# A change to a kernel

A Trainium2 kernel in raw Bass. Each change is traced through the code before it is run; then its result is given, and at the end why.

## The inputs

From the reference program:

~~~python
D_MODEL = 1024
BATCH = 1
SEQ = 512
DEPTH = 1
HEAD_DIM = 64
N_ATTN_HEADS = 8
N_DELTA_HEADS = 8
ATTN_WIDTH = N_ATTN_HEADS * HEAD_DIM
DELTA_WIDTH = N_DELTA_HEADS * HEAD_DIM
MIX_WIDTH = ATTN_WIDTH + DELTA_WIDTH
DILATED_BRANCHES = ((128, 1), (512, 4), (2048, 16))
PAD_UNIT = 2048
N_BUCKETS = 32
MAX_DISTANCE = 2048
CONV_WIDTH = 4
CHUNK = 64
D_FF = (8 * D_MODEL + 3 * 256 - 1) // (3 * 256) * 256
IN_WIDTH = 3 * ATTN_WIDTH + 4 * DELTA_WIDTH + 2 * N_DELTA_HEADS
EPS = 1e-6
NEG_INF = -1e30
DEPTH_2 = 2
CTX_LEN = 256
GRID_W = 64
N_MOD = 9
GROUP_W = 256
MIX_W = 4 * GROUP_W
FNET_HEADS = 4
FNET_HD = GROUP_W // FNET_HEADS
MLA_HEADS = 4
QK_NOPE = 64
QK_ROPE = 32
AXIS_ROPE = QK_ROPE // 2
V_HD = 64
Q_RANK = 192
KV_RANK = 128
ROPE_BASE = 10000.0
Q_BLOCK = 128
SGU_HEADS = 4
SGU_HD = GROUP_W // SGU_HEADS
SGU_CHUNK = 128
POOL_WINDOWS = (2, 4, 8, 16)
POOL_GROUPS = len(POOL_WINDOWS)
POOL_HD = GROUP_W // POOL_GROUPS
D_FF_2 = 2816
OFF_F = 0
def setup_inputs(seed=0):
    out = dict(first_inputs(seed))
    for name, value in second_inputs(seed + 1).items():
        if name != "x":
            out[name + "_2"] = value
    return out
def setup_inputs(seed=0):
    import zlib
    import numpy as np
    out = dict(_drawn_inputs(seed))
    spreads = {}
    factors = {'norm_attn_g': 3.919,
     'rel_bias': 2.96,
     'delta_norm_g': 7.399,
     'norm_ffn_g': 4.03,
     'ctx_2': 8.0,
     'c_ctx_2': 2.881,
     'g_q_2': 8.0,
     'w_uq_2': 2.883,
     'g_kv_2': 8.0,
     'g_sgu_2': 3.536,
     'b_sgu_2': 3.76,
     's_pool_2': 2.739,
     'g_ffn2_2': 2.702}
    for name, (base, spread) in spreads.items():
        noise = np.random.default_rng([zlib.crc32(name.encode()), seed]).standard_normal(out[name].shape)
        drawn = base * np.exp(spread * noise) if base else spread * noise
        out[name] = jnp.asarray(drawn.astype(out[name].dtype))
    for name, factor in factors.items():
        out[name] = (out[name] * factor).astype(out[name].dtype)
    return out
~~~

## The kernel

This version passes the check below. Parts that the changes do not touch are left out, as marked.

~~~python
from contextlib import ExitStack
import math
import numpy as np
import concourse.bass as bass
from concourse import mybir
F32 = mybir.dt.float32
F32R = mybir.dt.float32r
ALU = mybir.AluOpType
ACT = mybir.ActivationFunctionType
AX_X = mybir.AxisListType.X
P = 128
D = 1024
KT = D // P
SEQ = 512
CTX = 256
HD = 64
# ... lines 17 to 19 left out
N_BUCKETS, MAX_DISTANCE = 32, 2048
# ... lines 21 to 25 left out
HEADS2 = 4
Q_RANK, KV_RANK, ROPE = 192, 128, 32
GW = 256
# ... lines 29 to 31 left out
SKEW = 640
def shape_constants():
# ... lines 34 to 39 left out
    same = e // CHUNK == t // CHUNK
# ... lines 41 to 62 left out
    count = (d <= 128).astype(int) + (d % 4 == 0) + (d % 16 == 0)
    seen = (d >= 0) & (count > 0) & (np.arange(SKEW) < 639)
# ... lines 65 to 70 left out
    for name, length in (("main", SEQ), ("ctx", CTX)):
        a = 2 * np.pi / length * (np.arange(length)[:, None] * np.arange(length)[None, :] % length)
        norm = 1 / math.sqrt(length * HD)
        both = np.stack([np.cos(a) * norm, np.sin(a) * norm], 1)
        both = both.reshape(length // P, P, 2, length).transpose(1, 2, 0, 3)
# ... lines 76 to 78 left out
        for w in (2, 4, 8, 16):
            lo, hi = np.clip(t - w // 2, 0, length), np.clip(t - w // 2 + w, 0, length)
            inv.append(np.tile((1 / (hi - lo)).astype(np.float32), (HD, 1)))
# ... lines 82 to 87 left out
    c["rope"] = np.tile(np.stack([np.cos(ang), np.sin(ang)], 1), (4, 1, 1)).astype(np.float32)
    turn = np.zeros((P, P), np.float32)
# ... lines 90 to 97 left out
class Lane:
    def __init__(self, sem):
        self.sem, self.count, self.steps = sem, 0, []
    def do(self, emit, after=()):
        self.count += 1
        self.steps.append((marks(after), emit, self.sem, 1))
        return (self.sem, self.count)
    def play(self, engine):
        seen = {}
        for waits, emit, sem, amount in self.steps:
# ... lines 108 to 112 left out
            if last is not None:
                last.then_inc(sem, amount)
# ... lines 115 to 120 left out
class Counter:
    def __init__(self, sem):
        self.sem, self.count = sem, 0
class Bank:
    def __init__(self, ap):
        self.ap, self.taken, self.last = ap, False, ()
# ... lines 127 to 131 left out
        self.last, self.taken = after, False
# ... lines 133 to 135 left out
    def next(self):
        b = self.banks[self.n % len(self.banks)]
        self.n += 1
        while self.skip and b.taken and any(not x.taken for x in self.banks):
            b = self.banks[self.n % len(self.banks)]
            self.n += 1
        assert not b.taken, "taken again before its readers were queued"
        b.taken = True
        return b
class Part:
    def __init__(self, name, tokens, h, hn, col):
        self.name, self.T, self.h, self.hn, self.col = name, tokens, h, hn, col
        self.h_ready, self.hn_ready, self.hn_free = (), (), ()
        self.unfinished, self.squares, self.mean_ready, self.mean, self.mean_free = False, (), None, None, ()
class Program:
    def __init__(self, nc, ctx, inp, const, out, debug, plan):
        self.nc, self.inp, self.const, self.out, self.debug = nc, inp, const, out, debug
        self.ctx = ctx
        sem = lambda n: ctx.enter_context(nc.semaphore(n))
        self.pe, self.act, self.dve, self.pool, self.sp = (
            Lane(sem(n)) for n in ("pe_done", "act_done", "dve_done", "pool_done", "sp_unused"))
        self.stage_sems = [Counter(sem(f"stage{i}_landed")) for i in range(STAGES)]
        self.misc_sems = [Counter(sem(f"misc{i}_landed")) for i in range(24)]
        self.misc_n = 0
        self.out_landed = Counter(sem("out_landed"))
        self.at, self.names = 16512, 0
# ... lines 162 to 186 left out
        self.mix = Turn([Bank(psum[:, i, :]) for i in range(4, 8)], skip=True)
# ... lines 188 to 193 left out
        self.temps = Turn([Bank(self.tmp[:, i, :]) for i in range(4)], skip=True)
        self.dram_writes = []
        self.skew = nc.dram_tensor("skew", (HEADS1, P * SKEW), F32, kind="Internal").ap()
# ... lines 197 to 203 left out
    def area(self, name, n):
        return self.place(name, [P, n])[:, :]
    def halves(self, name, tiles, T):
        return [self.place(f"{name}_{part}", [P, tiles, T], F32R) for part in ("high", "low")]
    def everything(self):
        return [(l.sem, l.count) for l in (self.pe, self.act, self.dve, self.pool) if l.count] + \
            [(c.sem, c.count) for c in self.misc_sems if c.count]
    def dma(self, lane, out, in_, after=(), counter=None):
# ... lines 212 to 214 left out
        before = [(counter.sem, counter.count)] if counter.count else []
        counter.count += 16
        lane.steps.append((marks([after, before]), lambda e: e.dma_start(out, in_), counter.sem, 16))
        return (counter.sem, counter.count)
    def mm(self, out, pairs, after=(), close=True, open_=True):
        def emit(e):
            for i, (a, b) in enumerate(pairs):
                last = e.matmul(out, a, b, start=open_ and i == 0, stop=close and i == len(pairs) - 1)
            return last
        return self.pe.do(emit, after)
    def transposes(self, triples, after=()):
        def emit(e):
# ... lines 227 to 230 left out
    def v(self, name, *args, after=(), lane=None, **kw):
        table = {
            "tt": lambda e: e.tensor_tensor(*args, **kw), "ts": lambda e: e.tensor_scalar(*args, **kw),
            "stt": lambda e: e.scalar_tensor_tensor(*args, **kw), "copy": lambda e: e.tensor_copy(*args),
            "recip": lambda e: e.reciprocal(*args), "max": lambda e: e.reduce_max(*args, AX_X),
            "sum": lambda e: e.reduce_sum(*args, AX_X), "set": lambda e: e.memset(*args),
            "ttr": lambda e: e.tensor_tensor_reduce(*args, **kw),
            "scan": lambda e: e.tensor_tensor_scan(*args, **kw)}
        return (lane or self.dve).do(table[name], after)
    def a(self, out, in_, func, after=(), **kw):
        return self.act.do(lambda e: e.activation(out, in_, func, **kw), after)
    def bring(self, n):
# ... lines 243 to 246 left out
        landed = self.dma(self.sp, raw.rearrange("p (k n) -> p k n", k=nk),
# ... lines 248 to 251 left out
        slot = self.slots.next()
# ... lines 253 to 255 left out
        stage.free = [m]
# ... lines 257 to 279 left out
    def pieces(self, sources):
        stage = self.stages.next()
        counter = self.stage_sems[(self.stages.n - 1) % STAGES]
        before = [(counter.sem, counter.count)] if counter.count else []
        views = []
        for at, kp, nk, cols, src in sources:
            view = stage.ap[0:kp, at:at + nk * cols].rearrange("p (k n) -> p k n", k=nk)
            dst = view if len(src.shape) == 3 else view.rearrange("p k (h n) -> p k h n", h=src.shape[2])
            for k in range(nk):
                counter.count += 16
                self.sp.steps.append((marks([stage.free, before]), lambda e, d=dst[:, k], s=src[:, k]: e.dma_start(d, s),
                                      counter.sem, 16))
            views.append(view)
        return stage, views, (counter.sem, counter.count)
    def products(self, out, blocks, x, i0, after, first=True, last=True, cols=slice(None), each=None):
# ... lines 295 to 303 left out
        return done if each else self.mm(out, pairs, after, open_=first, close=last)
# ... lines 305 to 307 left out
    def linear(self, w, n_k, c0, width, parts, take, tile=P, background=True, middle=False):
        for at in range(0, width, tile):
            cols = min(tile, width - at)
            held = {}
            for k in range(0, n_k, KT):
                nk = min(KT, n_k - k)
                slot, view, ready = self.weights(w, k * P, nk, c0 + at, cols)
# ... lines 315 to 345 left out
    def mean_square_root(self, tiles, T, ones, scale, after, rows=P):
        bank = self.mix.next()
# ... lines 348 to 357 left out
    def square(self, part, k, ready, total=None):
        T = part.T
# ... lines 360 to 369 left out
        t.free = [m]
# ... lines 371 to 377 left out
        bank = self.mix.next()
        total = part.mean[:, 0:part.T]
        done = self.mm(bank.ap[:, 0:part.T], [(self.ones[:], total)], [part.squares, bank.free])
        part.mean_ready = self.v("ts", total, bank.ap[:, 0:part.T], 1.0 / D, EPS, ALU.mult, ALU.add, after=[done])
        bank.free = [part.mean_ready]
# ... lines 383 to 387 left out
        ready, part.mean_ready = part.mean_ready, None
# ... lines 389 to 396 left out
        bank.free = [m]
# ... lines 398 to 400 left out
    def modulated_norm(self, part, gain, shift, after=()):
        T = part.T
        self.bring_two()
        rinv, ready, t = self.residual_root(part)
        high, low = part.hn
        held, part.hn_ready = [], []
        for k in range(KT + 2):
            if k < KT:
# ... lines 409 to 411 left out
                if k % 2:
                    m = self.v("ts", xs, xs, gain[:, k, :], shift[:, k:k + 1], ALU.mult, ALU.add, after=[m, after],
                               lane=self.pool)
# ... lines 415 to 418 left out
            if k >= 2:
                x, xs, m = held[k - 2]
                m = self.v("tt", low[:, k - 2, :], xs, high[:, k - 2, :].bitcast(F32), ALU.subtract, after=[m],
                           lane=self.pool if k % 2 else None)
                x.free = [m]
                part.hn_ready.append(m)
        t.free = [m]
    def swiglu(self, parts, hidden, w_a, a0, w_b, b0, w_down, gate, hidden_free, meanwhile=None):
        for first, tiles in GROUPS:
# ... lines 428 to 464 left out
            for f in range(KT):
                slot, view, ready = self.weights(w_down, first * P, tiles, f * P)
# ... lines 467 to 480 left out
    def modulation(self, w, j, mod, vectors, ready, bias):
        stage, view, landed = self.weights(w, 0, KT, j * P, split=False)
        part = self.partials.next()
        m = [(), ()]
        both = len(vectors) == 2
# ... lines 486 to 493 left out
        stage.free = m
        def finish():
            bank = self.mix.next()
            def emit(e):
                for n in range(2):
                    at = n if both else 0
# ... lines 500 to 522 left out
        t.free = [m]
        return m
    def setup(self):
# ... lines 526 to 529 left out
        self.at = self.phase_base
# ... lines 531 to 567 left out
        bank = self.mix.next()
# ... lines 569 to 571 left out
        bank.free = [m]
# ... lines 573 to 584 left out
        self.main = Part("main", SEQ, self.h_main, None, 0)
        self.side = Part("ctx", CTX, self.h_ctx, None, 1)
        self.main.own_mean, self.side.own_mean = self.mean_main, self.mean_ctx
        for part, src in ((self.main, i["x"][0]), (self.side, i["ctx_2"][0])):
            nt = part.T // P
            x = self.area("tokens", nt * D).rearrange("p (a n) -> p a n", a=nt)
            landed = self.dma(sp, x, src.rearrange("(a p) n -> p a n", p=P))
# ... lines 592 to 608 left out
    def dump(self, name, ap, after):
        if name in self.debug:
            self.dram_writes.append(self.dma(self.sp, self.debug[name], ap, after=[after, self.everything()]))
            for lane in (self.pe, self.act, self.dve, self.pool, self.sp):
                lane.steps.append((marks(self.dram_writes[-1]), lambda e: None, None, 0))
    def distance_bias(self):
        table = self.area("table", SKEW)[0:N_BUCKETS + 1]
        relb = self.area("rel_bias", HEADS1)[0:N_BUCKETS + 1]
        wide = self.area("rel_wide", HEADS1 * P)[0:N_BUCKETS + 1].rearrange("p (h n) -> p h n", n=P)
        rows = [self.area("distances", SKEW) for _ in range(2)]
        table_ready = self.dma(self.sp, table, self.const["distance"])
        one = self.v("set", relb, 1.0, lane=self.pool)
# ... lines 621 to 623 left out
        free, self.skewed = [(), ()], []
# ... lines 625 to 637 left out
    def dilated_attention(self, gates_read, QA, KA, VA, Y, ready):
        E = Turn([Bank(self.area("bias", SEQ)) for _ in range(2)])
# ... lines 640 to 644 left out
        def scores(h, qt):
            k, po, n, c = h // 2, HD * (h % 2), (qt + 1) * P, 4 * h + qt
            if qt == 0:
                e = E.next()
                src = bass.AP(self.skew.tensor, h * P * SKEW + 127, [[SKEW - 1, P], [1, SEQ]])
# ... lines 650 to 667 left out
        def values(late):
            h, qt, s, sc, m, pt = late
            k, po, n = h // 2, HD * (h % 2), (qt + 1) * P
# ... lines 671 to 680 left out
            def emit(e):
# ... lines 682 to 700 left out
        bank = self.mix.next()
# ... lines 702 to 708 left out
        bank.free = [m]
# ... lines 710 to 717 left out
    def first_block(self):
        i, main, mod = self.inp, self.main, self.mod1
        self.at = self.phase_base + 4 * (3 * P + 6 * D)
# ... lines 721 to 736 left out
        before = self.everything()
        self.at = self.phase_base
# ... lines 739 to 744 left out
        main.hn = self.halves("hn", KT, SEQ)
# ... lines 746 to 749 left out
        main.hn_free = before
# ... lines 751 to 753 left out
        got = {}
# ... lines 755 to 780 left out
        bank = self.mix.next()
        kinds = (G, BT, BE, X1)
        done = self.transposes([(bank.ap[:, (a * 4 + n) * 8:(a * 4 + n + 1) * 8], r[:, a * P:(a + 1) * P], 8)
                                for a in range(4) for n, r in enumerate(kinds)],
                               [g_ready, kd_ready, be_ready, bank.free])
        TM = self.token_gates[:, :].rearrange("p (a k h) -> p a k h", a=4, k=4)
        tm_ready = self.v("copy", self.token_gates[:, :], bank.ap[:, 0:128], after=[done])
        bank.free = [tm_ready]
# ... lines 789 to 793 left out
        def take_v(n, f, ps, done, bank):
# ... lines 795 to 797 left out
            def turn():
                turned = self.mix.next()
# ... lines 800 to 807 left out
        self.at = gate_work
# ... lines 809 to 829 left out
        DD = DX[:, :, 0:SEQ]
# ... lines 831 to 842 left out
        before = self.everything()
        self.at = delta_base
# ... lines 845 to 862 left out
        two = lambda name, n: self.area(name, n)
# ... lines 864 to 867 left out
        def within_chunks(pair, work, turn):
            B_, U_, T_, W_ = (work[n].rearrange("p (o t) -> p o t", o=2) for n in "BUTW")
# ... lines 870 to 878 left out
            ready = []
            for o in range(2):
                h, po = 2 * pair + o, HD * o
# ... lines 882 to 889 left out
                for dst, rhs, mask in ((B_[:, o, :], t.ap, 0), (QKT[:, h, :], DD[:, pair, :], 1)):
                    bank = turn.next()
                    def emit(e, bank=bank, rhs=rhs, po=po):
# ... lines 893 to 905 left out
            for tile, outs in ((4 + pair, ((KBE, 2), (KD[:, :, 2 * pair * HD:2 * (pair + 1) * HD]
# ... lines 907 to 910 left out
                src = bank.ap.rearrange("p (a o n) -> p a o n", a=4, o=2)
# ... lines 912 to 931 left out
            def product(lhs, rhs, after):
                out = []
                for o in range(2):
                    bank = turn.next()
                    def emit(e, bank=bank, o=o):
# ... lines 937 to 964 left out
            def emit(e, bank=bank):
# ... lines 966 to 974 left out
            def emit(e, bank=bank):
# ... lines 976 to 981 left out
            m2 = self.a(DD[:, 4 + pair, :], bank.ap, ACT.Copy, after=[done_w])
# ... lines 983 to 991 left out
        bank = self.mix.next()
        done = self.transposes([(bank.ap[:, 0:P], masks[:, 2, :], P)], [consts, bank.free])
        self.below_ready = self.v("copy", self.mask_below, bank.ap[:, 0:P], after=[done])
        bank.free = [self.below_ready]
# ... lines 996 to 1000 left out
        self.at = after_norms
# ... lines 1002 to 1005 left out
        S = self.tmp[:, 0, 0:256].rearrange("p (k n) -> p k n", k=4)
# ... lines 1007 to 1013 left out
        for n in range(SEQ // CHUNK):
# ... lines 1015 to 1018 left out
            def emit(e, bank=bank_v, p0=p0, c=c):
# ... lines 1020 to 1024 left out
            def emit(e, bank=bank_o, c=c):
# ... lines 1026 to 1036 left out
            sg = self.v("tt", SG, S, EGL[:, :, n:n + 1].broadcast_to([P, 4, HD]), ALU.mult, after=[s_ready, solved],
                        lane=self.pool)
            def emit(e, bank=bank_s, p0=p0, a=a):
                for h, k, po in heads:
                    last = e.matmul(bank.ap[po:po + HD, k * HD:(k + 1) * HD], KD[p0:p0 + CHUNK, a, h * HD:(h + 1) * HD],
                                    VN[p0:p0 + CHUNK, h % 2, k, :], start=True, stop=True)
                return last
            done_s = self.pe.do(emit, [vn, bank_s.free])
            def emit(e, bank=bank_o, p0=p0, n=n):
                for h, k, po in heads:
                    last = e.matmul(bank.ap[po:po + HD, k * HD:(k + 1) * HD], VN[p0:p0 + CHUNK, h % 2, k, :],
# ... lines 1048 to 1050 left out
            done_o = self.pe.do(emit, [done_q])
            s_ready = self.v("tt", S, SG, quarter(bank_s.ap[:, 0:256]), ALU.add, after=[done_s, done_q, sg])
            bank_s.free = [s_ready]
            m = self.a(YD[:, :, c], quarter(bank_o.ap[:, 0:256]), ACT.Copy, after=[done_o, before])
# ... lines 1055 to 1057 left out
        self.temps.banks[0].free = self.temps.banks[1].free = idle
        self.dump("delta", YD, [m])
        parts_ready = [self.split(YA[:, k, :], Y[0][:, k, :], Y[1][:, k, :], [self.attention_done, idle]) for k in range(4)]
        def gated(f, ps, done):
            m = self.v("tt", ZS[:, f, :], ZS[:, f, :], ps, ALU.mult, after=[done, got["z"]])
            m = self.v("stt", YD[:, f, :], YD[:, f, :], self.norm_g, ZS[:, f, :], ALU.mult, ALU.mult, after=[m, self.small_ready])
            parts_ready.append(self.split(YD[:, f, :], Y[0][:, 4 + f, :], Y[1][:, 4 + f, :], [m, idle]))
            return parts_ready[-1]
        self.head_norm([YD[:, f, :] for f in range(4)], 4, 1.0 / HD, EPS, [m], sum_rows, spread, norm_rows, gated)
        self.dump("YD", YD, [parts_ready[-1]])
        self.dump("YA", YA, [parts_ready[-1]])
# ... lines 1069 to 1071 left out
        def take_out(n, f, ps, done, bank):
            m = self.v("stt", main.h[:, f, :], ps, vec(2)[:, f:f + 1], main.h[:, f, :], ALU.mult, ALU.add, after=[done, m_g1])
            bank.free = main_h[0] = [m]
            self.square(main, f, [m])
        self.linear(i["w_out"][0], KT, 0, D, [(Y, SEQ, parts_ready)], take_out)
        self.have_vectors(3 * KT)
        main.h_ready = main_h[0]
        self.dump("h1", main.h[:], main.h_ready)
        self.feed_forward_map()
        g = self.gains(0, "norm_ffn", vec(4), [self.mod_ready])
        self.modulated_norm(main, self.gain[:, :, 0:1], vec(3), [g])
        self.swiglu([main], [self.hidden["main"]], i["w_gate"][0], 0, i["w_up"][0], 0, i["w_down"][0], lambda part: vec(5),
                    self.hidden_free, meanwhile=lambda: self.norm_for_half_step(self.side, 0, "g_ffn1", 0))
        self.have_vectors(4 * KT)
        self.dump("h2", main.h[:], main.h_ready)
        self.plain_norm(main, "final", True)
        self.dump("x1", main.h[:], main.h_ready)
# ... lines 1089 to 1095 left out
    def plain_norm(self, part, name, again):
        T = part.T
        rinv, ready, t = self.residual_root(part)
        for k in range(KT):
            m = self.v("stt", part.h[:, k, 0:T], part.h[:, k, 0:T], self.column(name, 1, skip=k), rinv, ALU.mult, ALU.mult,
                       after=[ready])
            if again:
                self.square(part, k, [m], total=self.root)
        t.free = [m]
        part.h_ready = [m]
    def feed_forward_map(self):
        before = self.everything()
        self.at = self.phase_base
        self.hidden = {}
        for part in (self.side, self.main):
# ... lines 1111 to 1133 left out
    def gelu(self, x, ready):
        t = self.temps.next()
        u = t.ap[:, 0:x.shape[1]]
        c = 2 * math.sqrt(2 / math.pi)
        m = self.v("tt", u, x, x, ALU.mult, after=[ready, t.free], lane=self.pool)
        m = self.v("ts", u, u, 0.044715 * c, c, ALU.mult, ALU.add, after=[m])
        m = self.v("tt", u, u, x, ALU.mult, after=[m], lane=self.pool)
        m = self.a(u, u, ACT.Sigmoid, after=[m])
        m = self.v("tt", x, x, u, ALU.mult, after=[m])
        t.free = [m]
        return m
    def mixers(self, part, layer, kv_only):
        i, T, name = self.inp, part.T, part.name
        nt = T // P
        w_in = i["w_in_2"][layer]
        self.have_vectors((4 + N_MOD2 * layer + 6) * KT)
        mod = self.mod2[layer]
        rows = lambda j: mod[:, j * KT:(j + 1) * KT, part.col]
        base = self.everything()
        keys = SEQ + CTX
        own = 0 if name == "main" else SEQ
# ... lines 1155 to 1163 stand in the diff
        if kv_only:
# ... lines 1165 to 1172 stand in the diff
            WST, BB = tiled("w_sgu", HEADS2, P), tiled("b_sgu", 2, P)
            rope = tiled("rope", 2, SEQ)
            dft_area, pt_area = self.area("token_dft", 8 * SEQ), self.area("weights_t", max(6 * T, (nt + 1) * 512))
            score_area = self.area("scores", 2 * keys)
            dft = dft_area[:, 0:2 * nt * T].rearrange("p (c a t) -> p c a t", c=2, a=nt)
            self.at -= 4 * 2 * keys
            sums = [self.area("sums", T + 16) for _ in range(2)]
            R_ = tiled("head_products", 2, P)
            self.at += 4 * (2 * keys - 2 * (T + 16) - 2 * P)
            scores = Turn([Bank(score_area[:, n * keys:(n + 1) * keys]) for n in range(2)])
            PT = Turn([Bank(a[:, 0:6 * T].rearrange("p (a t) -> p a t", a=6)) for a in (pt_area, dft_area)])
            raw_ws = pt_area[:, nt * 512:nt * 512 + HEADS2 * P].rearrange("p (h n) -> p h n", h=HEADS2)
            YT = pt_area[:, 0:nt * 512].rearrange("p (a n) -> p a n", a=nt)
            hn_at = mixed_at = self.at
            part.hn = self.halves("hn", KT, T)
            self.at = hn_at
            YS = self.halves("mixed", KT, T)
        g = self.gains(part.col, f"g_mix{layer}", rows(4), [self.mod_ready])
        part.hn_free = base
# ... lines 1192 to 1195 left out
        def mixed(k, x, after, rows_=slice(None)):
            return self.split(x, YS[0][rows_, k, :], YS[1][rows_, k, :], [after, hn_read])
        got = {}
        def copy_to(dst, key):
            def put(n, f, ps, done, bank):
                m = self.a(dst(f), ps, ACT.Copy, after=[done, base])
                bank.free = [m]
                got[key] = m
            return put
        def rank_norm(tiles, rows_, gain, ready):
            rinv, m, t = self.mean_square_root(tiles, T, self.ones, 1.0 / (rows_ * len(tiles)), [ready], rows=rows_)
            for f, x in enumerate(tiles):
                last = self.v("stt", x, x, self.column(gain, 1, skip=f)[0:rows_], rinv[0:rows_], ALU.mult, ALU.mult, after=[m])
            t.free = [last]
            return last
        section(448, KV_RANK, P, copy_to(lambda f: CKV, "ckv"))
        repeat = self.small_const("repeat", self.const["repeat"])
        def put_kr(n, f, ps, done, bank):
            t = self.temps.next()
            m = self.a(t.ap[0:ROPE, 0:T], ps, ACT.Copy, after=[done, t.free])
            bank.free = [m]
# ... lines 1217 to 1227 stand in the diff
                (head_dft, self.const["head_dft"]), (turn, self.const["turn"]), (inv, self.const["pool_" + name]),
                (rope, self.const["rope"]), (dft, self.const["token_dft_" + name]),
                (raw_ws, i["w_sgu_2"][layer].rearrange("h p q -> p h q")))]
            for h in range(HEADS2):
                half = slice(HD * (h % 2), HD * (h % 2 + 1))
                loads.append(self.dma(sp, wf[half, h // 2, :], i["w_fnet_2"][layer, h], after=base))
                loads.append(self.dma(sp, wp[half, h // 2, :], i["w_pool_2"][layer, h], after=base))
# ... lines 1235 to 1240 stand in the diff
                got["p"] = m
            section(1120, GW, P, put_p)
            E = T + 16
            prev, windows = [got["p"]], []
            for k in range(2):
                z = PZ[:, k, :]
                held = self.temps.next()
                pooled = held.ap[:, 0:T]
                prev = [prev, held.free]
                s, w = z, 1
                for n in range(4 if k else 2):
                    reach = 2 ** n // 2 if n else 0
                    lo, hi = (1, E) if n == 0 else (2 ** n, E - 2 ** n + 1)
                    a_, b_ = (-1, 0) if n == 0 else (-reach, reach)
                    d = sums[n % 2]
                    prev = [self.v("tt", d[:, lo:hi], s[:, lo + a_:hi + a_], s[:, lo + b_:hi + b_], ALU.add, after=[prev, base])]
                    s = d
                    if n // 2 == k:
                        half = slice(HD * (n % 2), HD * (n % 2 + 1))
                        dst = pooled[half]
                        m = self.v("tt", dst, s[half, 8:8 + T], inv[half, k, :], ALU.mult, after=[prev, loads[2], base])
                        m = self.v("tt", dst, dst, z[half, 8:8 + T], ALU.subtract, after=[m])
                        prev = [m]
                windows.append((held, pooled, prev))
            def put_v(n, f, ps, done, bank):
                t = self.temps.next()
                x = t.ap[:, 0:T]
                m = self.a(x, ps, ACT.Copy, after=[done, t.free])
                bank.free = [m]
                m = self.gelu(x, [m])
                def turn_v():
                    turned = self.mix.next()
                    done = self.transposes([(turned.ap[:, a * P:(a + 1) * P], x[:, a * P:(a + 1) * P], P) for a in range(nt)],
                                           [m, turned.free])
                    t.free = [done]
                    got["v"] = self.a(V_[:, :, f * P:(f + 1) * P], turned.ap[:, 0:T].rearrange("p (a n) -> p a n", a=nt),
                                      ACT.Copy, after=[done, base])
                    turned.free = [got["v"]]
                self.jobs.append(turn_v)
            section(864, GW, P, put_v)
            def put_u(n, f, ps, done, bank):
                m = self.a(U_[:, f, :], ps, ACT.Copy, after=[done, base])
                bank.free = [m]
                got["u"] = self.gelu(U_[:, f, :], [m])
            section(608, GW, P, put_u)
            self.flush()
            for a in range(nt):
                t = self.temps.next()
                v3 = lambda x: x.rearrange("p (h d) -> p h d", h=HEADS2)
                sq, st = t.ap[:, 0:GW], t.ap[:, GW:GW + HEADS2]
                m = self.v("tt", sq, V_[:, a, :], V_[:, a, :], ALU.mult, after=[got["v"], t.free], lane=self.pool)
                m = self.v("sum", st, v3(sq), after=[m])
                m = self.v("ts", st, st, 1.0 / HD, EPS, ALU.mult, ALU.add, after=[m])
                m = self.a(st, st, ACT.Sqrt, after=[m])
                m = self.v("recip", st, st, after=[m])
                m = self.v("tt", v3(V_[:, a, :]), v3(V_[:, a, :]),
                           st.rearrange("p (h o) -> p h o", o=1).broadcast_to([P, HEADS2, HD]), ALU.mult, after=[m])
                t.free = [m]
            v_ready = m
            section(256, Q_RANK, 96, copy_to(lambda f: CQ[:, f, :], "cq"))
            q_ready = rank_norm([CQ[:, 0, :], CQ[:, 1, :]], 96, f"g_q{layer}", got["cq"])
            section(0, GW, P, copy_to(lambda f: F_[:, f, :], "f"))
            self.flush()
# ... lines 1304 to 1313 stand in the diff
            bank = self.mix.next()
            done = self.mm(bank.ap[:, 0:GW], [(CKV[:, a * P:(a + 1) * P], w_v[:, 0, :])], [bank.free])
            m = self.a(VT[:, own // P + a, :], bank.ap[:, 0:GW], ACT.Copy, after=[done, base])
# ... lines 1317 to 1346 stand in the diff
            def emit(e, bank=bank, po=po, k=k):
                for c in range(2):
                    last = e.matmul(bank.ap[po:po + HD, c * HD:(c + 1) * HD], head_dft[po:po + HD, c * HD:(c + 1) * HD],
                                    wf[po:po + HD, k, :], start=True, stop=True)
                return last
            done = self.pe.do(emit, [loads, bank.free])
            m = self.v("copy", R_[po:po + HD, k, :], bank.ap[po:po + HD, 0:P], after=[done])
            bank.free = [m]
        for a in range(nt):
            bank = [self.mix.next(), self.mix.next()]
            def emit(e, bank=bank, a=a):
                for h in range(HEADS2):
                    po, k = HD * (h % 2), h // 2
                    last = e.matmul(bank[h % 2].ap[:, k * P:(k + 1) * P], F_[po:po + HD, k, a * P:(a + 1) * P],
                                    R_[po:po + HD, k, :], start=True, stop=True)
                return last
            done = self.pe.do(emit, [m, got["f"], bank[0].free, bank[1].free])
            m2 = []
            for o in range(2):
                dst = YT[:, a, :].rearrange("p (c k o n) -> p o c k n", k=2, o=2, c=2)[:, o]
                m2.append(self.v("copy", dst, bank[o].ap[:, 0:2 * P].rearrange("p (k c n) -> p c k n", k=2, c=2),
                                 after=[done, base]))
                bank[o].free = [m2[-1]]
        for k in range(2):
            bank = self.mix.next()
            pairs = [(YT[:, a, c * GW + k * P:c * GW + (k + 1) * P], dft[:, c, a, :])
                     for c in range(2) for a in range(nt)]
            done = self.mm(bank.ap[:, 0:T], pairs, [m2, bank.free])
# ... lines 1375 to 1381 stand in the diff
        bank.free = [ws_ready]
        for k in range(2):
            bank = self.mix.next()
            def emit(e, bank=bank, k=k):
                for a in range(nt):
                    for o in range(2):
                        h = 2 * k + o
                        last = e.matmul(bank.ap[HD * o:HD * (o + 1), a * P:(a + 1) * P], V_[:, a, h * HD:(h + 1) * HD],
                                        WST[:, h, :], start=True, stop=True)
                return last
            done = self.pe.do(emit, [v_ready, ws_ready, bank.free])
            blocks = lambda x: x.rearrange("p (a n) -> p a n", n=P)
            t = self.temps.next()
            y = t.ap[:, 0:T]
            m = self.v("stt", blocks(y), blocks(bank.ap[:, 0:T]), self.column(f"g_sgu{layer}", 1, skip=k),
                       BB[:, k:k + 1, :].broadcast_to([P, nt, P]), ALU.mult, ALU.add, after=[done, t.free])
            bank.free = [m]
            m = self.v("tt", y, y, U_[:, k, :], ALU.mult, after=[m, got["u"]])
# ... lines 1400 to 1406 stand in the diff
                for o in range(2):
                    half = slice(HD * o, HD * (o + 1))
                    last = e.matmul(bank.ap[half, 0:T], wp[half, k, :], pooled[half], start=True, stop=True)
                return last
            done = self.pe.do(emit, [prev, bank.free])
            m = self.v("ts", pooled, bank.ap[:, 0:T], self.column(f"s_pool{layer}", 1, skip=k), None, ALU.mult,
                       after=[done])
            bank.free = [m]
# ... lines 1415 to 1421 stand in the diff
        mx, sm = self.small[:, 32:48], self.small[:, 48:64]
        pt_first = [(self.pe.sem, self.pe.count), (self.dve.sem, self.dve.count)]
        all_kv = [self.side.kv, part.kv]
        four = self.banks.banks + self.mix.banks
        assert not any(b.taken for b in four)
        pairs = Turn([Bank((self.ps[:, n:n + 2, :].rearrange("p a n -> p (a n)"), n)) for n in range(0, 8, 2)])
# ... lines 1428 to 1434 stand in the diff
            def emit(e):
# ... lines 1436 to 1446 stand in the diff
            m = self.v("ts", mx[:, c], mx[:, c], -scale, None, ALU.mult, after=[m])
            m = self.a(s.ap[:, 0:nk], wide[:, 0:nk], ACT.Exp, after=[m, s.free, pt_first], bias=mx[:, c], scale=scale,
                       accum_out=sm[:, c])
            bank.free = [m]
            m = self.v("recip", sm[:, c], sm[:, c], after=[m])
            m = self.v("ts", s.ap[:, 0:nk], s.ap[:, 0:nk], sm[:, c], None, ALU.mult, after=[m])
            return h, qt, s, m
        def weigh_values(h, qt, s, m):
            po, k = HD * (h % 2), h // 2
            q = slice(qt * P, (qt + 1) * P)
            if qt == 0:
                got["pt"] = PT.next()
            pt = got["pt"]
            bank = pairs.next()
            wide = bank.ap[0]
            done = self.transposes([(wide[:, a * P:(a + 1) * P], s.ap[:, a * P:(a + 1) * P], P) for a in range(nk // P)],
                                   [m, bank.free])
            s.free = [done]
            m = self.a(pt.ap[:, 0:nk // P, q], wide[:, 0:nk].rearrange("p (a q) -> p a q", q=P), ACT.Copy,
                       after=[done, pt.free, pt_first])
            bank.free = [m]
            def values():
                bank = pairs.next()
                out = bank.ap[0][po:po + HD, 0:T]
                done = self.mm(out, [(VT[:, k_lo // P + a, h * HD:(h + 1) * HD], pt.ap[:, a, 0:T]) for a in range(nk // P)],
                               [m, bank.free])
                pt.free = [done]
                got["attention"] = mixed(2 + k, out, [done], slice(po, po + HD))
                bank.free = [got["attention"]]
            if qt == nt - 1:
                self.jobs.append(values)
        late = []
        for h in range(HEADS2):
            for qt in range(nt):
                if len(late) == 2:
                    weigh_values(*late.pop(0))
                late.append(rows_of_scores(h, qt))
                if qt == (2 if nt > 2 else 0):
                    self.pump()
        while late:
            weigh_values(*late.pop(0))
        self.flush()
# ... lines 1489 to 1495 stand in the diff
            m = self.v("stt", part.h[:, f, 0:T], ps, rows(5)[:, f:f + 1], part.h[:, f, 0:T], ALU.mult, ALU.add, after=[done])
            bank.free = last[0] = [m]
            self.square(part, f, [m])
        if name == "main":
            assert mixed_at >= self.phase_base + 4 * 2 * KT * (2 * CTX + SEQ)
            self.feed_forward_map()
            if layer == 0:
                self.norm_for_half_step(self.side, layer, "g_ffn2", 6)
        self.linear(i["w_out_2"][layer], KT, 0, D, [(YS, T, y_ready)], take_out, background=False)
        self.finish_square(part)
# ... lines 1506 to 1516 stand in the diff
        if name not in self.loaded:
            n = len(self.loaded)
            view = self.small_consts[0:src.shape[0], n * P:n * P + src.shape[1]]
            self.loaded[name] = (view, self.dma(self.sp, view, src))
        return self.loaded[name]
    def second_block(self):
        main, side = self.main, self.side
        both = [main, side]
        for layer in range(2):
# ... lines 1526 to 1528 left out
            else:
                main.hn_free = self.hidden_free = self.everything()
            self.norm_for_half_step(main, layer, "g_ffn1", 0)
            self.half_step(both, layer, "g_ffn1", 0)
            self.dump(f"hf{layer}", main.h[:], main.h_ready)
            self.dump(f"hcf{layer}", side.h[:], side.h_ready)
            self.mixers(side, layer, layer == 1)
            self.dump(f"hcm{layer}", side.h[:], side.h_ready)
            self.mixers(main, layer, False)
            self.dump(f"hm{layer}", main.h[:], main.h_ready)
            self.hidden_free = self.everything()
            self.norm_for_half_step(main, layer, "g_ffn2", 6)
            self.half_step(both if layer == 0 else [main], layer, "g_ffn2", 6)
            self.dump(f"hl{layer}", main.h[:], main.h_ready)
        self.plain_norm(main, "final2", False)
        free = self.everything()
        self.at = self.phase_base
        stage = self.area("tokens_out", 4 * D).rearrange("p (a n) -> p a n", a=4)
        for a in range(4):
            for half in range(2):
                bank = self.mix.next()
                done = self.transposes([(bank.ap[:, k * P:(k + 1) * P], main.h[:, 4 * half + k, a * P:(a + 1) * P], P)
                                        for k in range(4)], [main.h_ready, bank.free])
                m = self.v("copy", stage[:, a, half * 512:(half + 1) * 512], bank.ap, after=[done, free])
                bank.free = [m]
            self.dram_writes.append(self.dma(self.sp, self.out[0, a * P:(a + 1) * P, :], stage[:, a, :], after=[m],
                                             counter=self.out_landed))
        self.sp.steps.append((marks(self.dram_writes), lambda e: None, None, 0))
# ... lines 1557 to 1573 left out
def kernel(**inputs):
# ... lines 1575 to 1578 left out
    for name, a in inputs.items():
        a = np.ascontiguousarray(a)
        arrays["in_" + name] = a
        inp[name] = nc.dram_tensor("in_" + name, a.shape, F32, kind="ExternalInput").ap()
# ... lines 1583 to 1591 left out
~~~

## The check

Each version is built for the chip and then run in the instruction-level simulator with its race detector on. The run must end, and the outputs must be finite and agree with the reference within bounds. A version can fail by a data race, a semaphore race, a deadlock, NaN or inf, wrong values, a read of memory that it has not written, or a refusal by the build. The simulator fills memory that was never written with NaN and refuses most reads of bytes that still belong to an earlier tile.

## Change 1, to the kernel above

~~~diff
--- before.py
+++ after.py
@@ -1155,9 +1155,9 @@
         tiled = lambda name, k, n: self.area(name, k * n).rearrange("p (k n) -> p k n", k=k)
         self.at = self.phase_base
         if part is self.side:
-            self.kv = tiled("k_nope", 2, keys), self.area("k_rope", keys), tiled("values", keys // P, GW)
+            self.kv = tiled("keys", HEADS2, keys), tiled("values", keys // P, GW)
             self.kv_end = self.at
-        KN, KR, VT = self.kv
+        KH, VT = self.kv
         self.at = self.kv_end
         CKV = self.area("kv_rank", T)
         after_kv = self.at
@@ -1165,8 +1165,10 @@
             part.hn = self.halves("hn", KT, T)
         else:
             CQ = tiled("q_rank", 2, T)[0:96]
-            QN, QR = tiled("q_nope", 2, T), self.area("q_rope", T)
-            F_, U_, V_, PZ = tiled("fourier", 2, T), tiled("sgu_u", 2, T), tiled("sgu_v", nt, GW), tiled("pool", 2, T + 16)
+            QH = tiled("queries", HEADS2, T)
+            self.at -= 4 * HEADS2 * T
+            F_, V_ = tiled("fourier", 2, T), tiled("sgu_v", nt, GW)
+            U_, PZ = tiled("sgu_u", 2, T), tiled("pool", 2, T + 16)
             head_dft, turn = self.area("head_dft", P), self.area("turn", P)
             inv = tiled("inverse", 2, T)
             wf, wp = tiled("w_fnet", 2, HD), tiled("w_pool", 2, HD)
@@ -1217,11 +1219,12 @@
             wide = self.mix.next()
             done = self.mm(wide.ap[:, 0:T], [(repeat[0][0:ROPE], t.ap[0:ROPE, 0:T])], [m, repeat[1], wide.free])
             t.free = [done]
-            m = self.a(KR[:, own:own + T], wide.ap[:, 0:T], ACT.Copy, after=[done, base])
+            t = self.temps.next()
+            x = t.ap[HD:HD + ROPE, 0:T]
+            m = self.a(x, wide.ap[HD:HD + ROPE, 0:T], ACT.Copy, after=[done, t.free])
             wide.free = [m]
-            got["kr"] = m
+            got["kr"] = t, x, m
         section(576, ROPE, ROPE, put_kr)
-        kr_ready = got["kr"]
         kv_ready = rank_norm([CKV], P, f"g_kv{layer}", got["ckv"])
         if not kv_only:
             loads = [self.dma(sp, o, c, after=base) for o, c in (
@@ -1235,6 +1238,13 @@
                 b = i["b_sgu_2"][layer, h]
                 loads.append(self.dma(sp, BB[half, h // 2, :], bass.AP(b.tensor, b.offset, [[0, HD], [1, P]]), after=base))
             pads = self.v("set", PZ, 0.0, after=base, lane=self.pool)
+        t, x, kr_ready = got["kr"]
+        if name == "main":
+            kr_ready = self.turned(x, turn, rope, [kr_ready, loads])
+        kr_ready = self.a(KH[HD:HD + ROPE, :, own:own + T], x.rearrange("p (o t) -> p o t", o=1)
+                          .broadcast_to([ROPE, HEADS2, T]), ACT.Copy, after=[kr_ready, base])
+        t.free = [kr_ready]
+        if not kv_only:
             def put_p(n, f, ps, done, bank):
                 m = self.a(PZ[:, f, 8:8 + T], ps, ACT.Copy, after=[done, pads])
                 bank.free = [m]
@@ -1304,10 +1314,10 @@
             hn_read = [(self.pe.sem, self.pe.count)]
         src = i["w_ukv_2"][layer].rearrange("(k p) (h n) -> p k h n", p=P, h=HEADS2)
         slot, (w_k, w_v), landed = self.pieces([(0, P, 1, GW, src[:, :, :, 0:HD]), (GW, P, 1, GW, src[:, :, :, HD:2 * HD])])
-        for k in range(2):
+        for h in range(HEADS2):
             bank = self.mix.next()
-            done = self.mm(bank.ap[:, 0:T], [(w_k[:, 0, k * P:(k + 1) * P], CKV)], [landed, kv_ready, bank.free])
-            m = self.a(KN[:, k, own:own + T], bank.ap[:, 0:T], ACT.Copy, after=[done, base])
+            done = self.mm(bank.ap[0:HD, 0:T], [(w_k[:, 0, h * HD:(h + 1) * HD], CKV)], [landed, kv_ready, bank.free])
+            m = self.a(KH[0:HD, h, own:own + T], bank.ap[0:HD, 0:T], ACT.Copy, after=[done, base])
             bank.free = [m]
         kn_ready = m
         for a in range(nt):
@@ -1317,30 +1327,9 @@
             bank.free = [m]
         slot.free = [done]
         vt_ready = m
-        if name == "main":
-            kr_ready = self.turned(KR[:, 0:T], turn, rope, [kr_ready, loads])
         part.kv = [kn_ready, vt_ready, kr_ready]
         if kv_only:
             return
-        src = i["w_uq_2"][layer].rearrange("(k p) (h n) -> p k h n", p=96, h=HEADS2)
-        slot, (w_nope, w_rope), landed = self.pieces([(0, 96, 2, GW, src[:, :, :, 0:HD]),
-                                                      (2 * GW, 96, 2, P, src[:, :, :, HD:HD + ROPE])])
-        for k in range(2):
-            bank = self.mix.next()
-            done = self.mm(bank.ap[:, 0:T], [(w_nope[:, n, k * P:(k + 1) * P], CQ[:, n, :]) for n in range(2)],
-                           [landed, q_ready, bank.free])
-            m = self.a(QN[:, k, :], bank.ap[:, 0:T], ACT.Copy, after=[done, base])
-            bank.free = [m]
-        qn_ready = m
-        bank = self.mix.next()
-        done = self.mm(bank.ap[:, 0:T], [(w_rope[:, n, :], CQ[:, n, :]) for n in range(2)], [bank.free])
-        slot.free = [done]
-        qr_ready = self.a(QR, bank.ap[:, 0:T], ACT.Copy, after=[done, base])
-        bank.free = [qr_ready]
-        if name == "main":
-            qr_ready = self.turned(QR, turn, rope, [qr_ready, loads])
-        self.dump(f"q_{name}{layer}", QN, [qn_ready])
-        self.dump(f"qr_{name}{layer}", QR, [qr_ready])
         for h in range(HEADS2):
             po, k = HD * (h % 2), h // 2
             bank = self.mix.next()
@@ -1375,7 +1364,6 @@
             m = mixed(k, bank.ap[:, 0:T], [done])
             bank.free = [m]
         fourier_ready = m
-        self.dump("fourier", QN, [])
         bank = self.mix.next()
         done = self.transposes([(bank.ap[:, h * P:(h + 1) * P], raw_ws[:, h, :], P) for h in range(HEADS2)], [loads, bank.free])
         ws_ready = self.v("copy", WST.rearrange("p h n -> p (h n)"), bank.ap, after=[done])
@@ -1400,7 +1388,21 @@
             m = mixed(4 + k, y, [m])
             t.free = [m]
         sgu_ready = m
-        self.dump("sgu", QN, [])
+        src = i["w_uq_2"][layer].rearrange("(k p) n -> p k n", p=96)
+        slot, (w_q,), landed = self.pieces([(0, 96, 2, HEADS2 * (HD + ROPE), src)])
+        turned = []
+        read = [(self.pe.sem, self.pe.count)]
+        for h in range(HEADS2):
+            bank = self.mix.next()
+            done = self.mm(bank.ap[0:HD + ROPE, 0:T], [(w_q[:, n, h * (HD + ROPE):(h + 1) * (HD + ROPE)], CQ[:, n, :])
+                                                       for n in range(2)], [landed, q_ready, bank.free])
+            m = self.a(QH[0:HD + ROPE, h, :], bank.ap[0:HD + ROPE, 0:T], ACT.Copy, after=[done, read])
+            bank.free = [m]
+            turned.append(m)
+        slot.free = [done]
+        if name == "main":
+            turned = [turned, [self.turned(QH[HD:HD + ROPE, h, :], turn, rope, [m, loads]) for h, m in enumerate(turned)]]
+        q_ready = turned
         for k, (held, pooled, prev) in enumerate(windows):
             bank = self.mix.next()
             def emit(e, bank=bank, k=k, pooled=pooled):
@@ -1415,7 +1417,6 @@
             m = mixed(6 + k, pooled, [m])
             held.free = [m]
         pool_ready = m
-        self.dump("pooling", QN, [])
         k_lo, k_hi = (0, keys) if name == "main" else (SEQ, keys)
         nk = k_hi - k_lo
         scale = (HD + ROPE) ** -0.5
@@ -1428,7 +1429,6 @@
         for n, b in enumerate(pairs.banks):
             b.free = [four[2 * n].free, four[2 * n + 1].free]
         def rows_of_scores(h, qt):
-            po, k = HD * (h % 2), h // 2
             bank = pairs.next()
             wide = bank.ap[0]
             q = slice(qt * P, (qt + 1) * P)
@@ -1436,11 +1436,9 @@
                 for lo in range(0, nk, 512):
                     n = min(512, nk - lo)
                     key = slice(k_lo + lo, k_lo + lo + n)
-                    e.matmul(wide[:, lo:lo + n], QN[po:po + HD, k, q], KN[po:po + HD, k, key], start=True, stop=False)
-                    last = e.matmul(wide[:, lo:lo + n], QR[ROPE * h:ROPE * (h + 1), q], KR[ROPE * h:ROPE * (h + 1), key],
-                                    start=False, stop=True, tile_position=(ROPE * h, 0))
+                    last = e.matmul(wide[:, lo:lo + n], QH[0:HD + ROPE, h, q], KH[0:HD + ROPE, h, key], start=True, stop=True)
                 return last
-            done = self.pe.do(emit, [all_kv, qn_ready, qr_ready, bank.free])
+            done = self.pe.do(emit, [all_kv, q_ready, bank.free])
             c = slice(h * nt + qt, h * nt + qt + 1)
             s = scores.next()
             m = self.v("max", mx[:, c], wide[:, 0:nk], after=[done])
@@ -1489,7 +1487,6 @@
         m = got["attention"]
         for n, b in enumerate(pairs.banks):
             four[2 * n].free = four[2 * n + 1].free = b.free
-        self.dump("attention", QN, [])
         y_ready = [m, fourier_ready, sgu_ready, pool_ready]
         last = [()]
         def take_out(n, f, ps, done, bank):
@@ -1506,11 +1503,12 @@
         part.h_ready = last[0]
     def turned(self, x, turn, rope, ready):
         bank, t = self.mix.next(), self.temps.next()
-        done = self.mm(bank.ap, [(turn, x)], [ready, bank.free])
-        m = self.v("tt", t.ap, bank.ap, rope[:, 1, :], ALU.mult, after=[done, t.free])
+        at = slice(HD, HD + ROPE)
+        done = self.mm(bank.ap[at], [(turn[at, at], x)], [ready, bank.free])
+        m = self.v("tt", t.ap[at], bank.ap[at], rope[at, 1, :], ALU.mult, after=[done, t.free])
         bank.free = [m]
-        m2 = self.v("tt", x, x, rope[:, 0, :], ALU.mult, after=[done])
-        m = self.v("tt", x, x, t.ap, ALU.add, after=[m, m2])
+        m2 = self.v("tt", x, x, rope[at, 0, :], ALU.mult, after=[done])
+        m = self.v("tt", x, x, t.ap[at], ALU.add, after=[m, m2])
         t.free = [m]
         return m
     def small_const(self, name, src):
~~~

### Trace

1. Hunks in order.
 - Buffers: `self.kv` becomes `KH` [P,4,768] plus `VT`.
 - `QN, QR` are removed; `QH` [P,4,T] is overlaid on `F_, V_`.
 - `put_kr` now leaves a temp slice at partitions 64:96.
 - After the loads, that slice is optionally rotated, then one ACT copy broadcasts it into `KH[64:96]`.
 - The key products run per head, M=64.
 - The old query block and the old rotation of KR go; debug dumps go.
 - A new query block stands after the SGU loop: `w_q`, M=96, four rotations.
 - The score product becomes one K=96 matmul.
 - `turned` works on partitions 64:96 only.

2. Space. Do the new areas fit and does the assertion hold? `KH` is 4*768 = 3072 words against 2304 before, so +768. Removing `QN, QR` gives back 3T: 1536 for main, 768 for ctx. Main shrinks by 768 words and ctx is unchanged. The `kv_only` pass grows by 768 words but holds only kv, CKV and `hn` (16*256 = 4096), far below main's extent.
 `mixed_at` for main, in words: 3072+1536+512 = 5120; CQ 1024, F 1024, V 1024, U 1024, PZ 1056 give 10272; head_dft and turn 256; inv 1024; wf and wp 256; WST and BB 768; rope 1024 give 13600; dft 4096, pt 3072, scores 1536 give 22304. The assertion needs 2*8*(512+512) = 16384. It holds.

3. Overlay extents. `self.at -= 4 * HEADS2 * T` rewinds by 4T words. `F_` is 2T and `V_` is nt*256 = 2T (T=512: 4*256 = 1024; T=256: 2*256 = 512). `QH` therefore covers exactly `F_` and `V_`; `U_` and `PZ` lie beyond it.

4. Overlay lifetimes. Could a query write land while `F_` or `V_` is still wanted? `F_` is read by the Fourier matmuls, `V_` by the SGU matmuls, both on PE and both queued above the new block. `V_` is also read by the Pool square and the DVE normalization, which lead to `v_ready`; the SGU matmul waits on it. `read = [(self.pe.sem, self.pe.count)]` is taken after the last SGU matmul is queued, and every copy has `after=[done, read]`. The count is attached to matmuls, which complete in program order according to the Trainium skill's TensorE page. The earlier writers of these bytes are covered through PE's waits on `got["f"]` and `v_ready`. The block after it uses `windows`, `wp` and temps, none of them in the overlay. Closed by `read`.

5. `put_kr`. The repeat matmul still writes rows 0:128 of `wide`. The old score code took rows 32h:32h+32 as head h's copy of one shared key, so rows 64:96 hold the same 32 values. ACT reads PSUM 64:96 and writes temp 64:96, waiting on `t.free`; `wide.free=[m]` follows. Legal: fp32, start partition 64.
 The temp stays taken through `rank_norm([CKV]...)`. Can four temps run out? The later `rank_norm` of CQ runs with two temps held by `windows`, on two tiles, so two free temps suffice; here three are free. `turned` then takes one more, making two taken. `t.free = [kr_ready]` releases the key before `windows` or `put_v` take theirs.

6. Key rotation. `turned(x, turn, rope, [kr_ready, loads])` runs only for main, which is called with `kv_only` False, so `loads` exists and all of its entries, the w/b ones included, are already appended. The matmul is lhsT `turn[64:96,64:96]`, rhs x at 64:96 [32,512], out bank 64:96. Row and column starts are both 64, which agrees with the operands' start partitions. The old call with an explicit `tile_position` had row starts up to 96; here 64 is a start that other matmuls (`po` = 64) take without it.
 Is the sub-block the whole rotation? The lines filling `turn` are left out. The old `turned(QR...)` served four heads of 32 rows independently, so `turn` has to keep each head within its own 32-row block; `rope` is tiled four times, so rows 64:96 equal any other group.
 DVE: `t.ap[at] = bank[at]*rope[at]` has one PSUM input; the other two operations have SBUF inputs all in quadrant 2. `m2` waits on `done`, the matmul's read of x; the final add waits on both. Sound.

7. Broadcast copy. Output `KH[64:96, :, own:own+T]` is [32,4,T], input [32,1,T] broadcast to [32,4,T]: a source may repeat, steps stay inside the partition, 2048 elements at most. It waits on `kr_ready` (DVE for main, ACT's own semaphore for ctx) and `base`. own = 0 for main (0..511) and 512 for ctx (512..767). Rows 64:96 are written for all heads.

8. Key products. h = 0, 1, 2, 3 take columns 0:64, 64:128, 128:192, 192:256 of `w_k`, out rows 0:64, copied to `KH[0:64,h]`. The old k-th block of 128 columns held the same two heads. `kn_ready = m` is the last ACT count, covering the earlier copies of that in-order lane. `slot.free = [done]` after the value loop still follows the last PE reader.

9. `part.kv = [kn_ready, vt_ready, kr_ready]` now precedes nothing that modifies KH: the rotation happens on the temp before the copy. The ctx `kv_only` path reaches this line too, with `t, x, kr_ready` unpacked outside the `if`.

10. Query weights. Source [192,384] becomes [96,2,384]; `len(src.shape) == 3`, so the view is used directly, two DMAs of [96,384], counter +32, the matmul waiting for the final total. Stage use is 768 words, the same as the old 512+256. Column h*96..h*96+95 is nope 64 then rope 32, as the old slices `0:HD` and `HD:HD+ROPE` show. `slot.free=[done]` is the last of the four. The move later leaves `CQ` intact, since its area is not overlaid. Could SP deadlock? The new DMAs wait only on `stage.free` and an earlier counter value, both recorded by work queued before them.

11. Query loop and rotation. Each head: bank taken, matmul K=96 over n = 0, 1 accumulating into rows 0:96, ACT copies, bank freed. `turned` for each head waits on that head's copy; the comprehension reads the old list before rebinding the name. Two temps are held by `windows`, one is taken by `turned`: within four. `q_ready` is then rebound to nested lists of three levels when placed in the wait list, the same depth as `all_kv`. The closure `rows_of_scores` sees the final value; the loop's own `q_ready` use precedes the rebinding.

12. Removed waits. `qn_ready` and `qr_ready` guarded QN and QR; `q_ready` replaces both, carrying the ACT tokens and, for main, the DVE ones. `KN, KR, QN, QR` have no remaining reads in the printed mixers, since the dumps naming QN go too. The inner `turned` in `turn_v` is that function's own local.

13. Scores. `QH[0:96,h,q]` [96,128] against `KH[0:96,h,key]`: main has n = 512 then 256 in two banks, ctx one run of 256. Each has its own `start=True, stop=True` on its own bank, so no accumulation is needed. The sum over 96 rows equals the 64-row plus 32-row sums. Every row 0:96 and column is written: ctx columns by the ctx pass, main columns by main, both in `all_kv`. Rows 96:128 are never read.

14. Weighing. No fault followed from any step. The riskiest new access is the ACT write of `QH` over `F_` and `V_`; `after=[done, read]` closes it. What remains open is small: the unseen construction of `turn`, and the builder's handling of the 32x32 matmul at partition 64. The forecast is that the version passes.

Verdict before the run: it passes the check (chance of passing: 88 in 100).

### Result

The version passed the check.

## Why change 1 passed

A near version failed with a data race:

~~~text
RaceCondition: Serialization hazard (Pool instruction with Q7 core 4 writing SBUF partitions 64-79 then Pool instruction with Q7 core 0 writing SBUF partitions 64-79): the earlier instruction is Pool instruction #233 and engine Pool is only synchronized with Pool instructions through #232 when the current instruction issues; two Q7 cores both reading, or both writing, the same 16 SBUF partitions at the same time can corrupt data and hang the Pool engine (seen on trn2 hardware). Make the Pool engine wait for the earlier instruction's completion before it issues the current one.
Earlier instruction:
[cut]
~~~

From that version to this one:

~~~diff
--- before.py
+++ after.py
@@ -1508,5 +1508,5 @@
         m = self.v("tt", t.ap[at], bank.ap[at], rope[at, 1, :], ALU.mult, after=[done, t.free])
         bank.free = [m]
-        m2 = self.v("tt", x, x, rope[at, 0, :], ALU.mult, after=[done], lane=self.pool)
+        m2 = self.v("tt", x, x, rope[at, 0, :], ALU.mult, after=[done])
         m = self.v("tt", x, x, t.ap[at], ALU.add, after=[m, m2])
         t.free = [m]
~~~

The most breakable place is `turned`, whose operands now lie at `at = slice(HD, HD + ROPE)`, partitions 64 to 95. The passing line is `m2 = self.v("tt", x, x, rope[at, 0, :], ALU.mult, after=[done])`, which runs on DVE. The near version differs only by `lane=self.pool`.

A Pool compute instruction counts its Q7 cores from its operand's start partition, so at start 64 core 0 writes 64-79; with a start of 0, core 4 writes those partitions. The message gives exactly this pair. The earlier instruction, #233, is likely `pads = self.v("set", PZ, 0.0, after=base, lane=self.pool)`: it is the last Pool instruction queued before main's key rotation, and nothing that `m2` waits on depends on it, which fits synchronization only through #232. The message's instruction text is cut, so this pair is not certain.

`after=[done]` waits for a PE matmul on the key, which does not depend on the memset. Different bytes do not help: the message's rule forbids two cores both writing the same 16 partitions. The Trainium skill agrees that consecutive Pool instructions are no barrier between cores. On DVE the multiply never enters the Pool stream, and the Pool instructions printed in `mixers` all start at partition 0.

The trace in hindsight. Step 6 is the nearest to the real risk: it follows `m2`'s wait on `done` and treats the operations as DVE ones, but does not say why the lane matters once x starts at 64. Step 14 ranks the `QH` overlay as riskiest; `read` does guard it, but the near run broke elsewhere.

Step 5's count of free temps rests on the left-out body of `mean_square_root`, and step 6's 32-row blocks on the left-out fill of `turn`. The pass settles both doubts for the checked run, as well as the matmul at partition 64 in the simulator; behaviour on the chip is not run.

To carry over. When operands move to a nonzero start partition, check the lane of each instruction on them: a Pool instruction there maps Q7 cores to partitions differently from a start-0 one, and needs a wait on the earlier Pool instruction even if the bytes differ.
